# A change to a kernel

A Trainium2 kernel in raw Bass. Each change is traced through the code before it is run; then its result is given, and at the end why.

## The inputs

From the reference program:

~~~python
D_MODEL = 1024
BATCH = 1
SEQ = 512
DEPTH = 1
D_MIX = D_MODEL
D_HG = D_MIX // 2
HG_HEAD_DIM = 128
HG_HEADS = D_HG // HG_HEAD_DIM
D_RG = D_MIX - D_HG
RG_BLOCKS = 8
RG_BLOCK_DIM = D_RG // RG_BLOCKS
RG_CONV_W = 4
RG_CONV_LEFT = RG_CONV_W // 2
RG_C = 8.0
D_FF = 2816
CHUNK = 64
EPS = 1e-6
N_MOD = 9
IN_COLS = 5 * D_HG + 2 * D_RG
kernel_name = "hymba_hgrn2_rglru_macaron_adaln"
~~~

The reference program's inputs, by name, type and shape:

~~~text
x: float32 [1, 512, 1024]
c: float32 [1, 1024]
w_ada: float32 [1, 1024, 9216]
b_ada: float32 [1, 9216]
ffn1_norm: float32 [1, 1024]
ffn1_w1: float32 [1, 1024, 2816]
ffn1_w3: float32 [1, 1024, 2816]
ffn1_w2: float32 [1, 2816, 1024]
mix_norm: float32 [1, 1024]
w_in: float32 [1, 1024, 3584]
hg_lb_fwd: float32 [2, 512]
hg_lb_bwd: float32 [2, 512]
hg_out_norm: float32 [1, 128]
rg_conv_w: float32 [1, 4, 512]
rg_conv_b: float32 [1, 512]
rg_wa_fwd: float32 [1, 8, 64, 64]
rg_ba_fwd: float32 [1, 512]
rg_wx_fwd: float32 [1, 8, 64, 64]
rg_bx_fwd: float32 [1, 512]
rg_lam_fwd: float32 [1, 512]
rg_wa_bwd: float32 [1, 8, 64, 64]
rg_ba_bwd: float32 [1, 512]
rg_wx_bwd: float32 [1, 8, 64, 64]
rg_bx_bwd: float32 [1, 512]
rg_lam_bwd: float32 [1, 512]
w_out: float32 [1, 1024, 1024]
ffn2_norm: float32 [1, 1024]
ffn2_w1: float32 [1, 1024, 2816]
ffn2_w3: float32 [1, 1024, 2816]
ffn2_w2: float32 [1, 2816, 1024]
final_norm: float32 [1024]
~~~

## The kernel

This version passes the check below. Parts that the changes do not touch are left out, as marked.

~~~python
from contextlib import ExitStack
import numpy as np
import concourse.bass as bass
from concourse import mybir
F32 = mybir.dt.float32
F32R = mybir.dt.float32r
U8 = mybir.dt.uint8
ALU = mybir.AluOpType
# ... lines 9 to 14 stand in the diff
KF = FF // P
TC = T // P
HEADS = 4
RT = 4
# ... lines 19 to 21 left out
HALF_UNITS = KF // 2
PAIR_UNITS = HALF_UNITS - 4
LEVELS = (64, 32, 16, 8, 4, 2, 1)
U_FFN1 = 0
U_MIX = U_FFN1 + 3 * KF
N_Z = 28
U_OUT = U_MIX + N_Z
U_FFN2 = U_OUT + 8
# ... lines 30 to 36 left out
OUT_BLOCKS = ([(k, o) for k in range(6) for o in range(4)] + [(k, o) for k in range(5) for o in (4, 5)]
# ... lines 38 to 41 left out
COLUMNS = 32
# ... lines 43 to 51 left out
def build(nc, xt, wu, wada, c_rows, vecs_in, bd_in, consts_in, out):
    with ExitStack() as ctx:
        place = [nc.sbuf_base + (-nc.sbuf_base) % 64]
        def at(name, shape, dt, offset):
            n = int(np.prod(shape[1:])) * (1 if dt == U8 else 4)
            return nc.alloc_sbuf_tensor_at(name, shape, dt, offset=offset), offset + (n + 63) // 64 * 64
# ... lines 58 to 60 left out
        def sem(name):
            return ctx.enter_context(nc.semaphore(name))
        x = sb("x", [P, KD, T])
        h_at = place[0]
        hhi = sb("hhi", [P, KD, T], F32R)
        hlo = sb("hlo", [P, KD, T], F32R)
# ... lines 67 to 70 left out
        ident = sb("ident", [P, P])
        ones = sb("ones", [P, P])
        epst = sb("epst", [P, 1])
        cs32 = sb("cs32", [P, KD, COLUMNS])
        mods = sb("mods", [P, N_MOD * KD])
        scale = sb("scale", [P, 3 * KD])
        gates = sb("gates", [P, 3 * KD])
        rms = sb("rms", [P, TC])
        rinv = sb("rinv", [P, TC])
        tmp = sb("tmp", [P, 2, T])
# ... lines 81 to 85 left out
        arena = place[0]
# ... lines 87 to 94 left out
        sq, off = at("sq", [P, 4, T], F32, off)
        silu_sb, off = at("silu_sb", [P, T], F32, off)
        g32, off = at("g32", [P, T], F32, off)
        sq0, _ = at("sq0", [P, KD, T], F32, off)
        ada, off = at("ada", [P, 4, D], F32, off)
        rows, _ = at("rows", [P, 2, T], F32, off)
# ... lines 101 to 107 stand in the diff
        vn, off = at("vn", [P, TC, T], F32, off)
        pt, off = at("pt", [P, TC * TC, P], F32, off)
# ... lines 110 to 125 left out
        hr, _ = at("hr", [P, RT, T], F32, off - RT * (T + 4) * 4)
        gg, _ = at("gg", [P, RT, T], F32, off)
        ra, off = at("ra", [P, RT, T], F32, off)
        on, _ = at("on", [P, HEADS, T], F32, off)
# ... lines 130 to 134 left out
        psum = ctx.enter_context(nc.psum_tensor("psum", [P, 8, T], F32))
        bank = [psum[:, b, :] for b in range(8)]
        def modq(q):
            return bank[6][:, 4 + 4 * q:8 + 4 * q]
# ... lines 139 to 147 stand in the diff
        rows_done, rows_copied, rows_added = sem("rows_done"), sem("rows_copied"), sem("rows_added")
        block_summed, block_ready, cs32_zero = sem("block_summed"), sem("block_ready"), sem("cs32_zero")
        extra_loaded = [sem(f"extra_loaded{i}") for i in range(2)]
        ada_loaded = [sem(f"ada_loaded{i}") for i in range(4)]
        raw_loaded = [sem(f"raw_loaded{i}") for i in range(2)]
        hi_done, lo_done, unit_used = sem("hi_done"), sem("lo_done"), sem("unit_used")
        ones_set, cs_done, small_done = sem("ones_set"), sem("cs_done"), sem("small_done")
        ada_added, mod_ready = sem("ada_added"), sem("mod_ready")
        cols_ready = sem("cols_ready")
        c_loaded, csr_done = sem("c_loaded"), sem("csr_done")
        sq_done, sq_added, sq_used = sem("sq_done"), sem("sq_added"), sem("sq_used")
        rms_done, rinv_done = sem("rms_done"), sem("rinv_done")
        rb_done, htmp_done = sem("rb_done"), sem("htmp_done")
# ... lines 161 to 166 stand in the diff
        conv_step, xc_ready = sem("conv_step"), sem("xc_ready")
        gates_summed, gate_evac, tanh_done, a_done = sem("gates_summed"), sem("gate_evac"), sem("tanh_done"), sem("a_done")
        a2_done, one_a2, root_done = sem("a2_done"), sem("one_a2"), sem("root_done")
        rg_step, rg_scanned = sem("rg_step"), sem("rg_scanned")
        clamped, k_done, ln_done = sem("clamped"), sem("k_done"), sem("ln_done")
# ... lines 172 to 177 left out
        on_step, on_done, yrg_done, yhi_done, y_ready = (sem("on_step"), sem("on_done"), sem("yrg_done"),
                                                         sem("yhi_done"), sem("y_ready"))
        def vec(name, i=0, n=1):
            return vecs[:, VEC[name] + i:VEC[name] + i + n]
        def mod(name, i=0, n=1):
            m = MODS.index(name) * KD + i
            return mods[:, m:m + n]
        SHIFT = ("sh1", "sh2", "sh3")
        STEPS = 4 + len(LEVELS)
# ... lines 187 to 205 left out
        def _(sp_):
# ... lines 207 to 212 left out
            for q in range(BLOCKS):
# ... lines 214 to 217 left out
                if q < 2:
                    for u in range(2):
                        sp_.dma_start((raw, raw2)[q][:, u, :], wu[2 * q + u]
                                      ).then_inc((raw_loaded, extra_loaded)[q][u], 16)
            with sp_.Fori(2, N_UNITS // 2) as j:
                for s in range(2):
# ... lines 224 to 247 stand in the diff
            for k in range(8):
                if k >= 4:
# ... lines 250 to 254 left out
                    pool.dma_start(ada[:, k % 4, :], wada[bass.ds(8 * j + k, 1)].rearrange("a p n -> p (a n)")
                                   ).then_inc(ada_loaded[k % 4], 16)
# ... lines 257 to 263 stand in the diff
            def square_a(dr, ct):
                gi = RT * dr + ct
# ... lines 266 to 277 left out
        def _(act):
            def hi(j, slot):
                act.wait_ge(raw_loaded[slot], 16 if isinstance(j, int) and j == 0 else 16 * j)
                if not (isinstance(j, int) and j == 0):
                    act.wait_ge(unit_used, 2 * j + (slot - 1))
                nc.scalar.activation(whi[:, slot, :], raw[:, slot, :], ACT.Copy).then_inc(hi_done, 1)
            def hi_u(u):
# ... lines 285 to 296 stand in the diff
            def hi_extra(slot):
                act.wait_ge(extra_loaded[slot], 16)
                nc.scalar.activation(whi2[:, slot, :], raw2[:, slot, :], ACT.Copy).then_inc(hi_done, 1)
            def first_h(d):
                act.wait_ge(block_ready, 2 * (d // 2) + 1)
                act.wait_ge(htmp_done, d + 1)
                nc.scalar.activation(hhi[:, d, :], tmp[:, d % 2, :], ACT.Identity, bias=mod("sh1", d)).then_inc(hhi_done, 1)
            def rows_copy(q):
                act.wait_ge(rows_done, 2 * q + 1)
# ... lines 306 to 316 stand in the diff
                nc.scalar.activation(whi[:, slot, :], raw[:, slot, :], ACT.Copy).then_inc(hi_done, 1)
            def up_step(n, f, fp, i):
                j = (U_FFN1, U_FFN2)[n] // 2 + 2 * i + fp
                is_early = isinstance(f, int) and KF * n + f < 2
# ... lines 321 to 345 left out
            def ffn_down(n):
                norm = (1, 3)[n]
                u0 = (U_FFN1, U_FFN2)[n] + 2 * KF
# ... lines 349 to 353 left out
                for half in range(2):
                    u = u0 + HALF_UNITS * half
                    hi_u(u + 2)
                    if half:
                        for d in range(4):
                            square(norm, d)
                    with act.Fori(0, (PAIR_UNITS if half else HALF_UNITS - 1) // 2) as i:
# ... lines 361 to 372 stand in the diff
            nc.scalar.preload_act_table(ACT.Sqrt)
            for d in range(KD):
# ... lines 375 to 381 stand in the diff
            first_h(1)
            rows_copy(1)
# ... lines 384 to 390 left out
            rows_copy(3)
            for d in range(6, 8):
# ... lines 393 to 399 stand in the diff
                return bank[m % 2]
            def z_post(m):
                what, i = Z_UNITS[m]
                hi_u(U_MIX + m + 2)
                if what == "v":
# ... lines 405 to 411 stand in the diff
                    nc.scalar.activation(rxp[:, i, 2:2 + T], src, ACT.Copy).then_inc(z_evac, 1)
                elif what == "g":
                    nc.scalar.activation(sg[:, i, :], src, ACT.Tanh, scale=0.5).then_inc(z_evac, 1)
                elif what == "gate":
                    act.wait_ge(rg_scanned, RT + i + 1)
                    nc.scalar.activation(gg[:, i, :], src, ACT.Copy).then_inc(z_evac, 1)
                else:
                    if what == "q" and i >= 2:
                        act.wait_ge(qk_done, 10 * (i - 1))
                        act.wait_ge(scored, STEPS * (i - 1))
                    slot = {"f": 0, "q": 1, "b": 2}[what]
                    nc.scalar.activation(w3[:, i % 2, slot, :], src, ACT.Tanh, scale=0.5).then_inc(z_evac, 1)
            def logs(h):
                if h:
                    act.wait_ge(cum_ready, 2 * h)
                for lane in range(2):
                    c = 4 * lane + h
                    act.wait_ge(clamped, 2 * h + lane + 1)
                    nc.scalar.activation(lg[:, 517 * lane:517 * lane + T], w3[:, h % 2, 2 * lane, :], ACT.Ln,
                                         bias=lbm[:, c:c + 1], scale=omh[:, c:c + 1]).then_inc(ln_done, 1)
# ... lines 432 to 512 left out
            def o_root(h):
                act.wait_ge(osum_done, h + 1)
                nc.scalar.activation(rms[:], sums(4), ACT.Sqrt, bias=epst[:],
                                     scale=1.0 / P).then_inc(orms_done, 1)
# ... lines 517 to 519 left out
            def y_upper(k):
                if k < RT:
                    act.wait_ge(yrg_done, k + 1)
                else:
                    act.wait_ge(on_done, k - 3)
# ... lines 525 to 531 stand in the diff
            for ct in range(1, RT):
                z_post(4 + ct)
# ... lines 534 to 606 left out
            o_copy(3)
            y_upper(6)
# ... lines 609 to 621 stand in the diff
        def _(dve):
            def lo(j, slot):
                dve.wait_ge(hi_done, 2 * j + (slot + 1))
                nc.vector.tensor_tensor(wlo[:, slot, :], raw[:, slot, :], whi[:, slot, :],
                                        ALU.subtract).then_inc(lo_done, 1)
            def lo_u(u):
                if u < N_UNITS:
                    lo(u // 2, u % 2)
# ... lines 630 to 669 left out
            def first_lower(d):
                dve.wait_ge(hhi_done, d + 1)
                nc.vector.scalar_tensor_tensor(hlo[:, d, :], tmp[:, d % 2, :], mod("sh1", d), hhi[:, d, :], ALU.add,
                                               ALU.subtract).then_inc(hlo_done, 1)
            def lower_extra(slot):
                dve.wait_ge(hi_done, 3 + slot)
                nc.vector.tensor_tensor(wlo2[:, slot, :], raw2[:, slot, :], whi2[:, slot, :], ALU.subtract
                                        ).then_inc(lo_done, 1)
# ... lines 678 to 696 stand in the diff
                after_first = not (isinstance(f, int) and KF * n + f == 0)
                if after_first:
                    lo(j + 1, 0)
                for k in ks[0:2]:
# ... lines 701 to 714 left out
            def update(n, d, src):
                if n == 1:
                    dve.wait_ge(unit_used, U_OUT + max(OUT_BLOCKS.index((KD - 1, d)) // 8 + 1, 5 + (d > 1)))
                else:
                    dve.wait_ge(unit_used, (U_FFN1, U_FFN2)[n // 2] + 2 * KF + HALF_UNITS
# ... lines 720 to 725 stand in the diff
                nc.vector.tensor_scalar(gates[:, KD * n:KD * n + KD], mod(g, 0, KD), (0.5, 1.0, 0.5)[n], None,
                                        ALU.mult).then_inc(cols_ready, 1)
                if sc:
                    nc.vector.scalar_tensor_tensor(scale[:, KD * (n + 1):KD * (n + 2)], mod(sc, 0, KD), 1.0,
                                                   vec(f"norm{n + 1}", 0, KD), ALU.add, ALU.mult).then_inc(cols_ready, 1)
            def ffn_down(n):
                branch, u0 = (0, 2)[n], (U_FFN1, U_FFN2)[n] + 2 * KF
                columns(branch)
                dve.wait_ge(cols_ready, (2, 5)[n])
                for half in range(2):
# ... lines 736 to 739 left out
                    if half:
                        for d in range(4):
                            update(branch, d, bank[4 + d])
                    with dve.Fori(0, (PAIR_UNITS if half else HALF_UNITS - 1) // 2) as i:
# ... lines 744 to 755 stand in the diff
            dve.wait_ge(vecs_loaded, 32)
            chain = [0]
# ... lines 758 to 822 left out
                mod_rows(i + 1)
            with dve.Fori(8, KF // 2) as i:
# ... lines 825 to 831 stand in the diff
            conv = [0]
# ... lines 833 to 868 left out
            def z_post(m):
                what, i = Z_UNITS[m]
                lo_u(U_MIX + m + 2)
                if what in "qg":
                    dst = w3[:, i % 2, 1, :] if what == "q" else sg[:, i, :]
                    dve.wait_ge(z_evac, EVACS[m])
                    nc.vector.scalar_tensor_tensor(dst, dst, 1.0, bank[m % 2], ALU.add, ALU.mult).then_inc(zq_done, 1)
                if what in "fb":
                    t = w3[:, i % 2, 2 * "fb".index(what), :]
                    dve.wait_ge(z_evac, EVACS[m])
                    nc.vector.tensor_scalar(t, t, TANH_MIN, None, ALU.max).then_inc(clamped, 1)
# ... lines 880 to 963 left out
            def y_lower(k):
# ... lines 965 to 971 stand in the diff
                convolve(m - 2)
            dve.wait_ge(mix_loaded, 48)
            nc.vector.tensor_copy(masks[:].rearrange("p a t -> p (a t)"), mask_f).then_inc(masks_set, 1)
            z_post(6)
# ... lines 976 to 1071 left out
            rms_inverse(3, orms_done, orinv_done)
            o_norm(3)
            lo_u(U_OUT + 5)
# ... lines 1075 to 1097 stand in the diff
                a, b = up[:, slot, col:col + P], low[:, slot, col:col + P]
                nc.tensor.matmul(dst, a, rhi, start=start, stop=False)
                nc.tensor.matmul(dst, a, rlo, start=False, stop=False)
                return nc.tensor.matmul(dst, b, rhi, start=False, stop=stop)
# ... lines 1102 to 1118 stand in the diff
                    if not (isinstance(f, int) and f < 2) or n:
                        pe.wait_ge((silu_done, gate_prod)[s], f + (KF * n - 1))
                    for k in range(KD):
                        ins = three(bank[2 * s + fp], s, k * P, hhi[:, k, :], hlo[:, k, :], k == 0, k == KD - 1)
                    ins.then_inc(unit_used, 1)
            def down_unit(half, slot, rhs, first, last, wait_for):
                wait_for()
                for t in range(2):
# ... lines 1127 to 1133 stand in the diff
            def ffn_down(n):
                u0 = (U_FFN1, U_FFN2)[n] + 2 * KF
                for half in range(2):
                    u = u0 + HALF_UNITS * half
                    def wait_for(u=u, half=half):
                        pe.wait_ge(lo_done, u + 1)
                        if half == 0:
                            pe.wait_ge(glo_done, KF * n + 2)
                            pe.wait_ge(mod_ready, N_MOD - 2)
# ... lines 1143 to 1149 stand in the diff
                                pe.wait_ge(lo_done, 2 * i + (v + 1))
                                if half == 0:
                                    pe.wait_ge(glo_done, 4 * i + (KF * n + 4 + 2 * s))
                            down_unit(half, v % 2, rhs_of(4 * i + (2 + 2 * s)), False, False, wait_in)
                    if half == 0:
                        for s in range(2):
                            v = u + HALF_UNITS - 2 + s
                            def wait_last(v=v, s=s):
# ... lines 1158 to 1194 stand in the diff
                                           start=True, stop=True)
                return ins
            def norm_rb(n):
                pe.wait_ge(rinv_done, n + 1)
                spread_roots(rb(n)).then_inc(rb_done, 1)
            pe.wait_ge(vecs_loaded, 32)
            pe.wait_ge(ones_set, 2)
            def block_rows(q, r):
# ... lines 1203 to 1205 left out
                for g in range(4):
                    k = 4 * r + g
                    pe.wait_ge(first_loaded[4 * q + k // 2], 16)
                    at_ = slice(COLUMNS * g, COLUMNS * g + COLUMNS)
# ... lines 1210 to 1267 left out
                first_unit(u, range(6, 8))
            with pe.Fori(1, KF // 2) as i:
# ... lines 1270 to 1291 stand in the diff
                else:
                    if part == 0 and m >= 4:
                        pe.wait_ge(z_evac, EVACS[m - 2])
                        if Z_UNITS[m - 2] in QG_COUNT:
# ... lines 1296 to 1304 stand in the diff
                z_half(m, 1)
            def gate_sums(dr, ct):
                gi = RT * dr + ct
                pe.wait_ge(xc_ready, ct + 1)
                pe.wait_ge(mix_loaded, 48)
# ... lines 1310 to 1316 stand in the diff
                ins.then_inc(gates_summed, 1)
            def scores(h, s):
# ... lines 1319 to 1323 left out
                dst = bank[4 + (STEPS * h + s) % 2]
# ... lines 1325 to 1369 left out
            def out_blocks(first, behind):
                for n in range(first, behind):
                    k, o = OUT_BLOCKS[n]
                    u = U_OUT + n // 8
                    if n % 8 == 0:
                        pe.wait_ge(lo_done, u + 1)
                    if n == 0:
                        pe.wait_ge(z_evac, EVACS[-1])
# ... lines 1378 to 1391 stand in the diff
            for r in range(HEADS):
# ... lines 1393 to 1415 left out
            pv(3)
            out_blocks(24, 26)
# ... lines 1418 to 1434 stand in the diff
    return b[k, o].reshape(-1, 8, P, P).transpose(0, 2, 1, 3).reshape(-1, P, UNIT)
def _col_units(w):
# ... lines 1437 to 1492 left out
~~~

## The check

Each version is built for the chip and then run in the instruction-level simulator with its race detector on. The run must end, and the outputs must be finite and agree with the reference within bounds. A version can fail by a data race, a semaphore race, a deadlock, NaN or inf, wrong values, a read of memory that it has not written, or a refusal by the build. The simulator fills memory that was never written with NaN and refuses most reads of bytes that still belong to an earlier tile.

## Change 1, to the kernel above

~~~diff
--- before.py
+++ after.py
@@ -9,6 +9,7 @@
 ACT = mybir.ActivationFunctionType
 P = 128
 T = 512
+HT = T // 2
 D = 1024
 FF = 2816
 KD = D // P
@@ -101,7 +102,7 @@
         off += 4 * D
         csr, off = at("csr", [P, D], F32, off)
         modt, off = at("modt", [P, KD], F32, off)
-        outt, _ = at("outt", [P, KD, T], F32, arena)
+        outt, _ = at("outt", [P, KD, T], F32, h_at)
         yhi, _ = at("yhi", [P, KD, T], F32R, h_at)
         ylo, _ = at("ylo", [P, KD, T], F32R, h_at + KD * T * 4)
         off = arena
@@ -139,9 +140,32 @@
         def of_block(t, q):
             return t[:, 0:2 * KD].rearrange("p (m d) -> p m d", m=2)[:, :, 2 * q:2 * q + 2]
         def sums(n):
-            return bank[(6, 6, 0, 6, 7)[n]][:, 0:TC]
+            return bank[6 if n == 0 else 7][:, 0:TC]
         def rb(n):
-            return bank[(7, 7, 1, 7, 7)[n]]
+            return bank[7]
+        def cols(hf):
+            return slice(hf * HT, hf * HT + HT)
+        def half_sums(n, hf):
+            return bank[((6, 7), (0, 3), (6, 7))[n - 1][hf]][:, 0:2]
+        def half_rb(n, hf):
+            return bank[((6, 7), (1, 4), (6, 7))[n - 1][hf]][:, 0:HT]
+        def half_out(n, d, hf):
+            return bank[((4, 5, 3, 4), (6, 7, 5, 6), (4, 5, 3, 4))[n - 1][2 * hf + d - 6]][:, 0:HT]
+        V_BANK = (2, 5, 3, 4)
+        def squares_at(n):
+            return KD + 10 * (n - 1)
+        def added_at(n):
+            return (4, 7, 9)[n - 1]
+        def used_at(n):
+            return 3 + 4 * (n - 1)
+        def roots_at(n):
+            return 1 + 2 * (n - 1)
+        def x_at(n, d, hf=0):
+            return 10 * (n - 1) + d + 1 + 2 * hf
+        def tile_at(n, d, hf):
+            if n == 1:
+                return KD + (d + 5 if d >= 4 else d + 1 + 4 * hf)
+            return KD + 12 + d + 1 + KD * hf
         vecs_loaded, mix_loaded = sem("vecs_loaded"), sem("mix_loaded")
         x_loaded = [sem(f"x_loaded{i}") for i in range(4)]
         first_loaded = [sem(f"first_loaded{i}") for i in range(4 * BLOCKS)]
@@ -161,6 +185,7 @@
         hhi_done, hlo_done = sem("hhi_done"), sem("hlo_done")
         zq_done, gelu_done = sem("zq_done"), sem("gelu_done")
         silu_done, gate_prod, ghi_done, glo_done = sem("silu_done"), sem("gate_prod"), sem("ghi_done"), sem("glo_done")
+        half_done, x_part = sem("half_done"), sem("x_part")
         x_ready, out_ready, stored = sem("x_ready"), sem("out_ready"), sem("stored")
         masks_set = sem("masks_set")
         v_copied, z_evac, rxp_zero = sem("v_copied"), sem("z_evac"), sem("rxp_zero")
@@ -224,24 +249,22 @@
                     sp_.wait_ge(lo_done, 2 * j + (s - 1))
                     sp_.dma_start(raw[:, s, :], wu[bass.ds(2 * j + s, 1)].rearrange("a p n -> p (a n)")
                                   ).then_inc(raw_loaded[s], 16)
-            for d in range(KD):
-                sp_.wait_ge(out_ready, d + 1)
-                sp_.dma_start(out[d * P:(d + 1) * P, :], outt[:, d, :]).then_inc(stored, 16)
-            sp_.wait_ge(stored, 16 * KD)
+            for hf in range(2):
+                for d in range(KD):
+                    sp_.wait_ge(out_ready, KD * hf + d + 1)
+                    sp_.dma_start(out[d * P:(d + 1) * P, cols(hf)], outt[:, d, cols(hf)]).then_inc(stored, 16)
+            sp_.wait_ge(stored, 16 * 2 * KD)
         @block.gpsimd
         def _(pool):
             def add_squares(n, part):
                 if part == 0:
-                    pool.wait_ge(sq_done, KD * n + 4)
+                    pool.wait_ge(sq_done, squares_at(n) + 4)
                     nc.gpsimd.tensor_tensor(sq[:, 0:2, :], sq[:, 0:2, :], sq[:, 2:4, :], ALU.add).then_inc(sq_added, 1)
-                    pool.wait_ge(sq_added, 4 * n + 1)
+                    pool.wait_ge(sq_added, added_at(n) + 1)
                     nc.gpsimd.tensor_tensor(sq[:, 0, :], sq[:, 0, :], sq[:, 1, :], ALU.add).then_inc(sq_added, 1)
-                else:
-                    pool.wait_ge(sq_done, KD * n + 6)
+                elif n != 2:
+                    pool.wait_ge(sq_done, squares_at(n) + 6)
                     nc.gpsimd.tensor_tensor(sq[:, 0, :], sq[:, 0, :], sq[:, 1, :], ALU.add).then_inc(sq_added, 1)
-                    pool.wait_ge(sq_done, KD * n + 7)
-                    pool.wait_ge(sq_added, 4 * n + 3)
-                    nc.gpsimd.tensor_tensor(sq[:, 0, :], sq[:, 0, :], sq[:, 2, :], ALU.add).then_inc(sq_added, 1)
             pool.wait_ge(sq_used, 3)
             pool.wait_ge(first_loaded[-1], 16)
             pool.dma_start(csr[:], c_rows).then_inc(c_loaded, 16)
@@ -257,7 +280,7 @@
             add_squares(1, 0)
             add_squares(1, 1)
             pool.wait_ge(unit_used, U_MIX)
-            pool.wait_ge(sq_used, 3 * 2)
+            pool.wait_ge(sq_used, used_at(2))
             pool.dma_start(bd[:], bd_in).then_inc(mix_loaded, 16)
             pool.dma_start(mask_f, consts_in[:, P + T:P + T + 7 * P]).then_inc(mix_loaded, 16)
             pool.dma_start(resets[:], consts_in[:, P:P + T]).then_inc(mix_loaded, 16)
@@ -285,12 +308,19 @@
                 if u < N_UNITS:
                     hi(u // 2, u % 2)
             def square(n, d):
-                act.wait_ge(x_ready, KD * (n - 1) + d + 1)
-                act.wait_ge(sq_used, 3 * n + (d >= 4))
+                act.wait_ge(x_ready, x_at(n, d))
+                act.wait_ge(sq_used, used_at(n) + (d >= 4))
                 nc.scalar.activation(sq[:, d % 4, :], x[:, d, :], ACT.Square).then_inc(sq_done, 1)
-            def root(n):
-                act.wait_ge(sq_used, 3 * (n + 1))
-                nc.scalar.activation(rms[:], sums(n), ACT.Sqrt, bias=epst[:], scale=1.0 / D).then_inc(rms_done, 1)
+            def square_half(n, d, hf):
+                act.wait_ge(x_ready, x_at(n, d, hf))
+                nc.scalar.activation(sq[:, d % 4, cols(hf)], x[:, d, cols(hf)], ACT.Square).then_inc(sq_done, 1)
+            def root_half(n, hf):
+                act.wait_ge(sq_used, used_at(n) + 3 + hf)
+                nc.scalar.activation(rms[:, 2 * hf:2 * hf + 2], half_sums(n, hf), ACT.Sqrt, bias=epst[:],
+                                     scale=1.0 / D).then_inc(rms_done, 1)
+            def first_root():
+                act.wait_ge(sq_used, 3)
+                nc.scalar.activation(rms[:], sums(0), ACT.Sqrt, bias=epst[:], scale=1.0 / D).then_inc(rms_done, 1)
             def first_square(d):
                 act.wait_ge(x_loaded[d // 2], 16)
                 nc.scalar.activation(sq0[:, d, :], x[:, d, :], ACT.Square).then_inc(sq_done, 1)
@@ -306,11 +336,34 @@
                 if q >= 2:
                     act.wait_ge(block_summed, q - 1)
                 nc.scalar.activation(rows[:, q % 2, :], bank[4], ACT.Copy).then_inc(rows_copied, 1)
-            def h_upper(n):
-                for d in range(KD):
-                    act.wait_ge(htmp_done, KD * n + d + 1)
-                    nc.scalar.activation(hhi[:, d, :], tmp[:, d % 2, :], ACT.Identity,
-                                         bias=mod(SHIFT[n], d)).then_inc(hhi_done, 1)
+            def h_upper(n, d, hf):
+                act.wait_ge(htmp_done, tile_at(n, d, hf))
+                at_ = slice(0, T) if n == 1 and d >= 4 else cols(hf)
+                nc.scalar.activation(hhi[:, d, at_], tmp[:, d % 2, at_], ACT.Identity,
+                                     bias=mod(SHIFT[n], d)).then_inc(hhi_done, 1)
+            def turn(n, u):
+                for d in (6, 7):
+                    square_half(n, d, 0)
+                root_half(n, 0)
+                if n < 3:
+                    hi_u(u)
+                square_half(n, 6, 1)
+                if n < 3:
+                    for d in range(3):
+                        h_upper(n, d, 0)
+                square_half(n, 7, 1)
+                if n < 3:
+                    h_upper(n, 3, 0)
+                    hi_u(u + 1)
+                root_half(n, 1)
+                if n == 2:
+                    for d in range(4, KD):
+                        h_upper(n, d, 0)
+                if n < 3:
+                    for d in range(KD):
+                        h_upper(n, d, 1)
+                        if n == 1 and d == 4:
+                            hi_u(u + 2)
             def hi_second(slot):
                 act.wait_ge(raw_loaded[slot], 32)
                 act.wait_ge(unit_used, slot + 1)
@@ -361,12 +414,10 @@
                         for s in range(2):
                             v = u + 3 + s
                             hi(i + v // 2, v % 2)
-                for d in range(4, KD):
-                    if d < 7:
-                        hi_u(u + PAIR_UNITS + d - 2)
+                for d in (4, 5):
+                    hi_u(u + PAIR_UNITS + d - 2)
                     square(norm, d)
-                root(norm)
-                hi_u(u + HALF_UNITS + 1)
+                turn(norm, u + HALF_UNITS)
             act.wait_ge(vecs_loaded, 32)
             act.wait_ge(cs32_zero, 1)
             nc.scalar.activation(cs32[:, :, 0], vec("c", 0, 8), ACT.Silu).then_inc(cs_done, 1)
@@ -375,7 +426,7 @@
                 first_square(d)
             act.wait_ge(ones_set, 2)
             rows_copy(0)
-            root(0)
+            first_root()
             hi(0, 0)
             hi(0, 1)
             first_h(0)
@@ -393,7 +444,6 @@
                 first_h(d)
             ffn_up(0)
             ffn_down(0)
-            h_upper(1)
             zi = {u: m for m, u in enumerate(Z_UNITS)}
             def z_bank(m):
                 act.wait_ge(unit_used, U_MIX + m + 1)
@@ -405,7 +455,7 @@
                     if i == 3:
                         act.wait_ge(unit_used, U_MIX + m + 1)
                         for c in range(TC):
-                            nc.scalar.activation(vn[:, c, :], bank[2 + c], ACT.Copy, scale=0.5).then_inc(v_copied, 1)
+                            nc.scalar.activation(vn[:, c, :], bank[V_BANK[c]], ACT.Copy, scale=0.5).then_inc(v_copied, 1)
                     return
                 src = z_bank(m)
                 if what == "rx":
@@ -525,7 +575,7 @@
                 act.wait_ge(unit_used, U_OUT)
                 src = hr[:, k, :] if k < RT else on[:, k - RT, :]
                 nc.scalar.activation(yhi[:, k, :], src, ACT.Copy).then_inc(yhi_done, 1)
-            for m in range(5):
+            for m in range(1, 5):
                 z_post(m)
             act.wait_ge(small_done, 2)
             gate_post(0, 0)
@@ -609,13 +659,11 @@
             o_root(3)
             hi_u(U_OUT + 5)
             y_upper(7)
-            for d in range(KD):
-                if d in (0, 2, 4):
+            for d in range(6):
+                if d in (0, 2):
                     hi_u(U_OUT + 6 + d // 2)
                 square(2, d)
-            root(2)
-            hi_u(U_OUT + 9)
-            h_upper(2)
+            turn(2, U_OUT + 8)
             ffn_up(1)
             ffn_down(1)
         @block.vector
@@ -678,19 +726,58 @@
             def rms_inverse(n, done, r_done):
                 dve.wait_ge(done, n + 1)
                 nc.vector.reciprocal(rinv[:], rms[:]).then_inc(r_done, 1)
-            def h_split(n):
-                dve.wait_ge(rb_done, n + 1)
-                dve.wait_ge(cols_ready, 2 * n)
+            def inverse_half(n, hf):
+                dve.wait_ge(rms_done, roots_at(n) + hf + 1)
+                nc.vector.reciprocal(rinv[:, 2 * hf:2 * hf + 2], rms[:, 2 * hf:2 * hf + 2]).then_inc(rinv_done, 1)
+            def h_scaled(n, d, hf):
+                if d == 0:
+                    dve.wait_ge(rb_done, roots_at(n) + hf + 1)
+                    dve.wait_ge(cols_ready, 2 * n)
+                if d >= 2:
+                    dve.wait_ge(hlo_done, tile_at(n, d - 2, 1 if n == 1 and d >= 4 else hf))
+                by = scale[:, KD * n + d:KD * n + d + 1]
+                if n == 1 and d >= 4:
+                    two = [t.rearrange("p (h t) -> p h t", h=2) for t in (tmp[:, d % 2, :], x[:, d, :])]
+                    nc.vector.scalar_tensor_tensor(two[0], two[1], by, psum[:, 6:8, 0:HT], ALU.mult, ALU.mult
+                                                   ).then_inc(htmp_done, 1)
+                else:
+                    nc.vector.scalar_tensor_tensor(tmp[:, d % 2, cols(hf)], x[:, d, cols(hf)], by, half_rb(n, hf), ALU.mult,
+                                                   ALU.mult).then_inc(htmp_done, 1)
+            def h_lower(n, d, hf):
+                dve.wait_ge(hhi_done, tile_at(n, d, hf))
+                at_ = slice(0, T) if n == 1 and d >= 4 else cols(hf)
+                nc.vector.scalar_tensor_tensor(hlo[:, d, at_], tmp[:, d % 2, at_], mod(SHIFT[n], d), hhi[:, d, at_], ALU.add,
+                                               ALU.subtract).then_inc(hlo_done, 1)
+            def turn(n, branch, u):
+                update_half(branch, 6, 0)
+                update_half(branch, 7, 0)
+                inverse_half(n, 0)
+                update_half(branch, 6, 1)
+                h_scaled(n, 0, 0)
+                h_scaled(n, 1, 0)
+                lo_u(u)
+                h_lower(n, 0, 0)
+                h_scaled(n, 2, 0)
+                h_lower(n, 1, 0)
+                update_half(branch, 7, 1)
+                h_scaled(n, 3, 0)
+                h_lower(n, 2, 0)
+                h_lower(n, 3, 0)
+                inverse_half(n, 1)
+                lo_u(u + 1)
+                if n == 2:
+                    for d in range(4, KD + 1):
+                        if d < KD:
+                            h_scaled(n, d, 0)
+                        if d > 4:
+                            h_lower(n, d - 1, 0)
                 for d in range(KD + 1):
+                    if n == 1 and d == 6:
+                        lo_u(u + 2)
                     if d < KD:
-                        if d >= 2:
-                            dve.wait_ge(hlo_done, KD * n + d - 1)
-                        nc.vector.scalar_tensor_tensor(tmp[:, d % 2, :], x[:, d, :], scale[:, KD * n + d:KD * n + d + 1],
-                                                       rb(n), ALU.mult, ALU.mult).then_inc(htmp_done, 1)
+                        h_scaled(n, d, 1)
                     if d:
-                        dve.wait_ge(hhi_done, KD * n + d)
-                        nc.vector.scalar_tensor_tensor(hlo[:, d - 1, :], tmp[:, (d - 1) % 2, :], mod(SHIFT[n], d - 1),
-                                                       hhi[:, d - 1, :], ALU.add, ALU.subtract).then_inc(hlo_done, 1)
+                        h_lower(n, d - 1, 1)
             def up_step(n, f, fp, i, mod_j=None):
                 j = (U_FFN1, U_FFN2)[n] // 2 + 2 * i + fp
                 ks = range(4 * fp, 4 * fp + 4) if mod_j is not None else ()
@@ -720,6 +807,21 @@
                                 + (0 if d < 4 else PAIR_UNITS + d - 3))
                 nc.vector.scalar_tensor_tensor(x[:, d, :], src, gates[:, KD * n + d:KD * n + d + 1], x[:, d, :],
                                                ALU.mult, ALU.add).then_inc(x_ready, 1)
+            def update_part(n, d):
+                dve.wait_ge(unit_used, (U_FFN1, U_FFN2)[n // 2] + 2 * KF + HALF_UNITS + PAIR_UNITS)
+                nc.vector.scalar_tensor_tensor(x[:, d, :], bank[d - 4], gates[:, KD * n + d:KD * n + d + 1], x[:, d, :],
+                                               ALU.mult, ALU.add).then_inc(x_part, 1)
+            def update_half(n, d, hf):
+                if hf == 0:
+                    dve.wait_ge(half_done, 2 * n + d - 5)
+                elif n == 1:
+                    dve.wait_ge(unit_used, U_OUT + d + 1)
+                else:
+                    dve.wait_ge(unit_used, (U_FFN1, U_FFN2)[n // 2] + 2 * KF + HALF_UNITS + PAIR_UNITS + d - 3)
+                if n != 1:
+                    dve.wait_ge(x_part, n + d - 5)
+                nc.vector.scalar_tensor_tensor(x[:, d, cols(hf)], half_out(n + 1, d, hf), gates[:, KD * n + d:KD * n + d + 1],
+                                               x[:, d, cols(hf)], ALU.mult, ALU.add).then_inc(x_ready, 1)
             def columns(n):
                 g, sc = ("g1", "g2", "g3")[n], ("sc2", "sc3")[n] if n < 2 else None
                 dve.wait_ge(mod_ready, N_MOD - 2)
@@ -744,12 +846,13 @@
                         for s in range(2):
                             v = u + 3 + s
                             lo(i + v // 2, v % 2)
-                for d in range(4, KD):
-                    if d < 7:
-                        lo_u(u + PAIR_UNITS + d - 2)
+                update_part(branch, 6)
+                update_part(branch, 7)
+                for d in (4, 5):
+                    lo_u(u + PAIR_UNITS + d - 2)
                     update(branch, d, bank[d - 4])
-                rms_inverse((1, 3)[n], rms_done, rinv_done)
-                lo_u(u + HALF_UNITS + 1)
+                if n == 0:
+                    turn(1, 0, u + HALF_UNITS)
             nc.vector.memset(ones[:], 1.0).then_inc(ones_set, 1)
             nc.vector.memset(epst[:], EPS).then_inc(ones_set, 1)
             nc.vector.memset(cs32[:], 0.0).then_inc(cs32_zero, 1)
@@ -825,7 +928,6 @@
                 for fp in range(2):
                     up_step(0, 2 * i + fp, fp, i)
             ffn_down(0)
-            h_split(1)
             zi = {u: m for m, u in enumerate(Z_UNITS)}
             nc.vector.memset(rxp[:, :, 0:2], 0.0).then_inc(rxp_zero, 1)
             nc.vector.memset(rxp[:, :, 2 + T:4 + T], 0.0).then_inc(rxp_zero, 1)
@@ -965,7 +1067,6 @@
                 dve.wait_ge(yhi_done, k + 1)
                 src = hr[:, k, :] if k < RT else on[:, k - RT, :]
                 nc.vector.tensor_tensor(ylo[:, k, :], src, yhi[:, k, :], ALU.subtract).then_inc(y_ready, 1)
-            z_post(0)
             z_post(1)
             for m in range(2, 6):
                 z_post(m)
@@ -1075,23 +1176,34 @@
             y_lower(7)
             columns(1)
             dve.wait_ge(cols_ready, 4)
-            for d in range(KD):
-                if d in (0, 4, 7):
-                    lo_u(U_OUT + (6 if d == 0 else 7 if d == 4 else 8))
+            for d in range(6):
+                if d in (0, 4):
+                    lo_u(U_OUT + 6 + d // 4)
                 update(1, d, bank[d])
-            rms_inverse(2, rms_done, rinv_done)
-            lo_u(U_OUT + 9)
-            h_split(2)
+            turn(2, 1, U_OUT + 8)
             for fp in range(2):
                 up_step(1, fp, fp, 0)
             with dve.Fori(1, KF // 2) as i:
                 for fp in range(2):
                     up_step(1, 2 * i + fp, fp, i)
             ffn_down(1)
-            dve.wait_ge(rb_done, 4)
+            def final(d, hf):
+                if d == 0:
+                    dve.wait_ge(rb_done, roots_at(3) + hf + 1)
+                nc.vector.scalar_tensor_tensor(outt[:, d, cols(hf)], x[:, d, cols(hf)], vec("norm3", d), half_rb(3, hf),
+                                               ALU.mult, ALU.mult).then_inc(out_ready, 1)
+            update_half(2, 6, 0)
+            update_half(2, 7, 0)
+            inverse_half(3, 0)
+            update_half(2, 6, 1)
+            for d in range(6):
+                final(d, 0)
+            update_half(2, 7, 1)
+            final(6, 0)
+            final(7, 0)
+            inverse_half(3, 1)
             for d in range(KD):
-                nc.vector.scalar_tensor_tensor(outt[:, d, :], x[:, d, :], vec("norm3", d), rb(3), ALU.mult,
-                                               ALU.mult).then_inc(out_ready, 1)
+                final(d, 1)
         @block.tensor
         def _(pe):
             def three(dst, slot, col, rhi, rlo, start, stop, up=whi, low=wlo):
@@ -1102,17 +1214,23 @@
             def up_step(n, f, fp, i):
                 j = (U_FFN1, U_FFN2)[n] // 2 + 2 * i + fp
                 if isinstance(f, int) and f == 0:
-                    for t in range(KD + 2):
-                        for s, k in ((0, t), (1, t - 2)):
-                            if not 0 <= k < KD:
-                                continue
-                            if k == 0:
-                                pe.wait_ge(lo_done, 2 * j + 1 + s)
-                            if s == 0:
-                                pe.wait_ge(hlo_done, KD * (0, 2)[n] + k + 1)
-                            ins = three(bank[2 * s], s, k * P, hhi[:, k, :], hlo[:, k, :], k == 0, k == KD - 1)
-                            if k == KD - 1:
-                                ins.then_inc(unit_used, 1)
+                    for hf in range(2):
+                        for t in range(KD + 4):
+                            for s, k in ((0, t), (1, t - 4)):
+                                if not 0 <= k < KD:
+                                    continue
+                                if k == 0:
+                                    pe.wait_ge(lo_done, 2 * j + 1 + s)
+                                if s == 0:
+                                    pe.wait_ge(hlo_done, tile_at(2, k, hf))
+                                ins = three(bank[2 * s][:, cols(hf)], s, k * P, hhi[:, k, cols(hf)], hlo[:, k, cols(hf)],
+                                            k == 0, k == KD - 1)
+                                if hf and k == KD - 1:
+                                    ins.then_inc(unit_used, 1)
+                            if hf == 0 and t == 2:
+                                half_sums_of(2, 1)
+                            if hf == 0 and t == 5:
+                                half_rb_of(2, 1)
                     return
                 for s in range(2):
                     pe.wait_ge(lo_done, 2 * j + (s + 1))
@@ -1127,7 +1245,7 @@
                     rhi, rlo = rhs(t)
                     for d in range(4):
                         ins = three(bank[(4, 0)[half] + d], slot, (4 * t + d) * P, rhi, rlo, first and t == 0,
-                                    last and t == 1)
+                                    last and t == 1 and (half == 0 or d >= 2))
                 ins.then_inc(unit_used, 1)
             def rhs_of(k):
                 return lambda t: tuple(g[:, bass.ds(k + t, 1), :].rearrange("p a t -> p (a t)") for g in (ghi, glo))
@@ -1143,7 +1261,7 @@
                         else:
                             pe.wait_ge(glo_done, KF * n + KF)
                     down_unit(half, u % 2, rhs_of(0), True, False, wait_for)
-                    with pe.Fori(0, (PAIR_UNITS - 1 if half else HALF_UNITS - 3) // 2) as i:
+                    with pe.Fori(0, (PAIR_UNITS - 3 if half else HALF_UNITS - 3) // 2) as i:
                         for s in range(2):
                             v = u + 1 + s
                             def wait_in(v=v, s=s, half=half):
@@ -1158,37 +1276,74 @@
                                 pe.wait_ge(lo_done, v + 1)
                                 pe.wait_ge(glo_done, KF * n + KF - 2 + 2 * s)
                             down_unit(0, v % 2, rhs_of(KF - 4 + 2 * s), False, s == 1, wait_last)
-                norm_sums((1, 3)[n], 0)
-                for d in range(4):
-                    v = u0 + HALF_UNITS + PAIR_UNITS + d
-                    pe.wait_ge(lo_done, v + 1)
+                for s in range(2):
+                    v = u0 + HALF_UNITS + PAIR_UNITS - 2 + s
+                    def wait_pair(v=v):
+                        pe.wait_ge(lo_done, v + 1)
+                    down_unit(1, v % 2, rhs_of(2 * PAIR_UNITS - 4 + 2 * s), False, s == 1, wait_pair)
+                norm = (1, 3)[n]
+                def unit_of(d):
+                    return u0 + HALF_UNITS + PAIR_UNITS + d - 4
+                def last_blocks(d, hf, ks):
+                    v = unit_of(d)
+                    if (d, hf) == (7, 1):
+                        pe.wait_ge(x_ready, x_at(norm, 6))
+                    for k in ks:
+                        rhi, rlo = (r[:, cols(hf)] for r in rhs_of(KF - 8 + k)(0))
+                        ins = three(half_out(norm, d, hf), v % 2, k * P, rhi, rlo, k == 0, k == 7)
+                    return ins
+                for d in (4, 5):
+                    pe.wait_ge(lo_done, unit_of(d) + 1)
                     for k in range(8):
                         rhi, rlo = rhs_of(KF - 8 + k)(0)
-                        ins = three(bank[d], v % 2, k * P, rhi, rlo, False, k == 7)
+                        ins = three(bank[d - 4], unit_of(d) % 2, k * P, rhi, rlo, False, k == 7)
                     ins.then_inc(unit_used, 1)
+                    if d == 4:
+                        norm_sums(norm, 0)
+                for d in (6, 7):
+                    pe.wait_ge(lo_done, unit_of(d) + 1)
+                    last_blocks(d, 0, range(8)).then_inc(half_done, 1)
+                    if d == 6:
+                        norm_sums(norm, 1)
+                last_blocks(6, 1, range(4))
+                half_sums_of(norm, 0)
+                last_blocks(6, 1, range(4, 8)).then_inc(unit_used, 1)
+                last_blocks(7, 1, range(2))
+                half_rb_of(norm, 0)
+                last_blocks(7, 1, range(2, 8)).then_inc(unit_used, 1)
             def norm_sums(n, part):
-                if part == 0 and n:
-                    pe.wait_ge(x_ready, KD * (n - 1) + 4)
-                if part < 2:
-                    pe.wait_ge(sq_added, 4 * n + 2 + 2 * part)
+                if part == 0:
+                    pe.wait_ge(x_ready, x_at(n, 3))
+                    if n != 2:
+                        pe.wait_ge(x_part, n + 1)
+                both = n == 2 and part
+                if both:
+                    pe.wait_ge(sq_done, squares_at(n) + 6)
                 else:
-                    pe.wait_ge(sq_done, KD * n + 8)
-                slot = (0, 0, 3)[part]
-                for c in range(TC):
-                    ins = nc.tensor.matmul(sums(n)[:, c:c + 1], sq[:, slot, c * P:(c + 1) * P], ones[:, 0:1],
-                                           start=(part == 0 and c == 0), stop=(part == 2), skip_group_check=True)
+                    pe.wait_ge(sq_added, added_at(n) + 2 + part)
+                for slot in range(2 if both else 1):
+                    for c in range(TC):
+                        ins = nc.tensor.matmul(half_sums(n, c // 2)[:, c % 2:c % 2 + 1], sq[:, slot, c * P:(c + 1) * P],
+                                               ones[:, 0:1], start=(part == 0 and c % 2 == 0), stop=False,
+                                               skip_group_check=True)
                 ins.then_inc(sq_used, 1)
+            def half_sums_of(n, hf):
+                pe.wait_ge(sq_done, squares_at(n) + 8 + 2 * hf)
+                for slot in (2, 3):
+                    for c in (2 * hf, 2 * hf + 1):
+                        ins = nc.tensor.matmul(half_sums(n, hf)[:, c % 2:c % 2 + 1], sq[:, slot, c * P:(c + 1) * P], ones[:, 0:1],
+                                               start=False, stop=(slot == 3), skip_group_check=True)
+                ins.then_inc(sq_used, 1)
+            def half_rb_of(n, hf):
+                pe.wait_ge(rinv_done, roots_at(n) + hf + 1)
+                for c in range(2):
+                    i = 2 * hf + c
+                    ins = nc.tensor.matmul(half_rb(n, hf)[:, c * P:(c + 1) * P], rinv[:, i:i + 1].broadcast_to([P, P]), ident[:],
+                                           start=True, stop=True)
+                ins.then_inc(rb_done, 1)
             def keep_busy(b, n):
                 for _ in range(n):
                     nc.tensor.matmul(bank[b][:, 0:P], ident[:], ones[:], start=True, stop=True)
-            def norm_turn(n, b):
-                norm_sums(n, 1)
-                keep_busy(b, 3)
-                norm_sums(n, 2)
-                keep_busy(b, 5)
-                norm_rb(n)
-                if n < 3:
-                    keep_busy(b, 11)
             def spread_roots(dst):
                 for c in range(TC):
                     ins = nc.tensor.matmul(dst[:, c * P:(c + 1) * P], rinv[:, c:c + 1].broadcast_to([P, P]), ident[:],
@@ -1270,22 +1425,18 @@
                 for fp in range(2):
                     up_step(0, 2 * i + fp, fp, i)
             ffn_down(0)
-            norm_turn(1, 5)
             zi = {u: m for m, u in enumerate(Z_UNITS)}
-            def z_half(m, part):
+            def z_half(m, part, hf=0):
                 u = U_MIX + m
                 what, i = Z_UNITS[m]
                 if part == 0:
                     pe.wait_ge(lo_done, u + 1)
                 if what == "v":
                     k = 2 * i + part
-                    if i == 0:
-                        pe.wait_ge(hlo_done, KD + k + 1)
-                    elif part == 0:
-                        pe.wait_ge(hlo_done, KD + 2 * i + 2)
+                    pe.wait_ge(hlo_done, tile_at(1, k, hf))
                     a, b = (w[:, u % 2, part * T:(part + 1) * T] for w in (whi, wlo))
-                    for c in range(TC):
-                        dst, cc = bank[2 + c], slice(c * P, (c + 1) * P)
+                    for c in range(TC) if i >= 2 else (2 * hf, 2 * hf + 1):
+                        dst, cc = bank[V_BANK[c]], slice(c * P, (c + 1) * P)
                         nc.tensor.matmul(dst, hhi[:, k, cc], a, start=(k == 0), stop=False)
                         nc.tensor.matmul(dst, hhi[:, k, cc], b, start=False, stop=False)
                         ins = nc.tensor.matmul(dst, hlo[:, k, cc], a, start=False, stop=(k == KD - 1))
@@ -1296,9 +1447,9 @@
                             pe.wait_ge(zq_done, QG_COUNT[Z_UNITS[m - 2]])
                     for k in range(4 * part, 4 * part + 4):
                         if m == 2:
-                            pe.wait_ge(hlo_done, KD + k + 1)
+                            pe.wait_ge(hlo_done, tile_at(1, k, 1))
                         ins = three(bank[m % 2], u % 2, k * P, hhi[:, k, :], hlo[:, k, :], k == 0, k == KD - 1)
-                if part == 1:
+                if part == 1 and (m >= 2 or hf):
                     ins.then_inc(unit_used, 1)
             def z_unit(m):
                 z_half(m, 0)
@@ -1310,7 +1461,7 @@
                 if gi:
                     pe.wait_ge(gate_evac, 2 * (gi - (dr and ct > 0)))
                 if dr:
-                    pe.wait_ge(v_copied, 2)
+                    pe.wait_ge(v_copied, TC)
                 for w in range(2):
                     ins = nc.tensor.matmul(bank[gate_bank(dr, ct) + w], bd[:, 2 * dr + w, ct, :], xc[:, ct, :],
                                            start=True, stop=True)
@@ -1378,14 +1529,19 @@
                         pe.wait_ge(gate_evac, 16)
                     if n == OUT_BLOCKS.index((0, 4)):
                         evac_wait(pe, 3, STEPS - 1)
-                    if n == OUT_BLOCKS.index((0, 6)):
-                        pe.wait_ge(on_done, HEADS)
                     if o == 0:
                         pe.wait_ge(y_ready, k + 1)
                     ins = three(bank[o], u % 2, n % 8 * P, yhi[:, k, :], ylo[:, k, :], k == 0, k == KD - 1)
                     if n % 8 == 7:
                         ins.then_inc(unit_used, 1)
-            for m in range(13):
+            z_half(0, 0)
+            half_sums_of(1, 1)
+            z_half(0, 1)
+            half_rb_of(1, 1)
+            for m, hf in ((1, 0), (0, 1), (1, 1)):
+                for part in range(2):
+                    z_half(m, part, hf)
+            for m in range(2, 13):
                 z_unit(m)
                 if 4 <= m < 8:
                     gate_sums(0, m - 4)
@@ -1418,17 +1574,35 @@
             o_sums(3)
             out_blocks(26, 28)
             o_rb(3)
-            out_blocks(28, 58)
+            out_blocks(28, 48)
+            pe.wait_ge(on_done, HEADS)
+            def last_blocks(o, hf, ks):
+                if hf:
+                    pe.wait_ge(x_ready, x_at(2, o - 1))
+                for k in ks:
+                    ins = three(half_out(2, o, hf), o % 2, k * P, yhi[:, k, cols(hf)], ylo[:, k, cols(hf)], k == 0, k == KD - 1)
+                return ins
+            for o in (6, 7):
+                pe.wait_ge(lo_done, U_OUT + o + 1)
+                last_blocks(o, 0, range(KD)).then_inc(half_done, 1)
             norm_sums(2, 0)
-            out_blocks(58, 64)
-            norm_turn(2, 2)
+            norm_sums(2, 1)
+            last_blocks(6, 1, range(4))
+            half_sums_of(2, 0)
+            last_blocks(6, 1, range(4, KD)).then_inc(unit_used, 1)
+            last_blocks(7, 1, range(2))
+            half_rb_of(2, 0)
+            last_blocks(7, 1, range(2, KD)).then_inc(unit_used, 1)
             for fp in range(2):
                 up_step(1, fp, fp, 0)
             with pe.Fori(1, KF // 2) as i:
                 for fp in range(2):
                     up_step(1, 2 * i + fp, fp, i)
             ffn_down(1)
-            norm_turn(3, 5)
+            keep_busy(2, 4)
+            half_sums_of(3, 1)
+            keep_busy(2, 4)
+            half_rb_of(3, 1)
 def _block_units(w, blocks):
     b = w.reshape(-1, P, KD, P).transpose(0, 2, 1, 3)
     k, o = (np.array(v) for v in zip(*blocks))
~~~

### Trace

**Step 1, the hunks in order.**
- Constants: `HT = 256`. `outt` moves from `arena` to `h_at`, over `hhi`.
- Helpers: half columns, `half_sums`, `half_rb`, `half_out`, `V_BANK = (2, 5, 3, 4)` and the count functions. New semaphores `half_done`, `x_part`.
- SP: 16 half stores. Pool: new `sq_added` and `sq_done` bases; norm 2 omits its part 1.
- ACT: `square_half`, `root_half`, per-tile `h_upper`, `turn`; `z_post(0)` goes.
- DVE: `h_scaled`, `h_lower`, `turn`, `update_part`, `update_half`, `final`; `z_post(0)` goes.
- PE: half-column `up_step`, `last_blocks`, `half_sums_of`, `half_rb_of`, split v units, `v_copied` raised to TC; `norm_turn` goes.

**Step 2, counts.** Each norm from 1 on makes six full squares and four halves, so `squares_at` is 8, 18, 28. `x_ready` also rises by 10: d=0..5, then (6,0)=7, (7,0)=8, (6,1)=9, (7,1)=10, exactly `x_at`. `sq_used` rises by 4 (two `norm_sums`, two `half_sums_of`) from 3: 3, 7, 11. `sq_added` starts at 4, adds 3, 2, 3: bases 4, 7, 9. `roots_at` 1, 3, 5 matches two roots each. Norm 1 makes 4+4+4 tiles, reaching 20; norm 2 starts at `KD + 12` = 20. `half_done` targets are 1,2 / 3,4 / 5,6; `x_part` targets 1,2 / 3,4. All agree.

**Step 3, units of the second down half.** With KF=22, HALF_UNITS=11, PAIR_UNITS=7. PE runs unit u, then 2 trips of 2, then 2 pairs: 7 units, with rhs k up to 9 and then 10..13. The last blocks use 14..21. `u + HALF_UNITS` is U_MIX in FFN 1. ACT splits up to u+8 in the loop, u+9 and u+10 at d=4,5, then U_MIX, U_MIX+1 and U_MIX+2 in `turn`. Removing `z_post(0)` removes only the U_MIX+2 split, now at `if n == 1 and d == 4` on ACT and `d == 6` on DVE.

**Step 4, PSUM reuse in FFN down.** Is bank 4 free for (6,0)? It held d=0. `norm_sums(norm, 0)` precedes it on PE and waits `x_at(n, 3)` (banks 4..7 read) and `x_part >= n + 1` (banks 2, 3 read). Then (6,0) goes to 4, (7,0) to 5, (6,1) to 3, (7,1) to 4 again. The last waits `x_at(norm, 6)`, the read of bank 4. Sums live in 6 and 7, untouched by any other start until `half_rb_of`, which waits for `rinv_done`, after the root read them. The Trainium skill's PSUM page says a start clears bits over the whole bank, not data; c=0 and c=2 are in different banks, and each bank starts once.

**Step 5, could the turn for norm 1 deadlock?** DVE updates (6,0),(7,0); ACT squares them; PE, after four blocks of (6,1), sums them (`sq_done` 16); ACT roots at `sq_used` 6; DVE inverts. PE finishes (6,1), runs two blocks of (7,1), and spreads. DVE updates (6,1), scales 0 and 1, and needs `lo_u(U_MIX)`; ACT issues `hi_u(u)` once unit u+9 is used, which (6,1) grants. ACT squares (6,1), then uppers 0..2; DVE's lower 0 and scale 2 feed the third. DVE updates (7,1) before scale 3, as ACT's order wants. `root_half(1,1)` needs `sq_used` 7, from `half_sums_of(1, 1)` after `z_half(0, 0)`, whose tile and lo are ready. DVE inverts, then `lo_u(u + 1)`. PE's (1,0) needs that lo and tiles 11,12, available. `hi_u(U_MIX+2)` needs unit 0 used, which (0,1) signals after tiles 13,14. It drains.

**Step 6, v banks.** Hf 0 writes 2 and 5; bank 5 was read by `update_half(0,7,0)`, earlier on DVE than tile 9. Hf 1 writes 3 and 4 after tile 13, which follows `update_half(0,7,1)`. Each bank starts at k=0 only. `gate_sums` now waits for all four copies, covering bank 3 being third. Scores' own waits are left out; its banks 4 and 5 stay within the old set.

**Step 7, the merged read.** For n=1, d>=4, `psum[:, 6:8, 0:HT]` is one PSUM input spanning both spreads. Bank 6 survives since later writes before these reads end go to 7, 0 and 2..5. `tmp` reuse waits for `hlo_done` at `tile_at(1, d - 2, 1)`: d=4 waits 15, d=5 waits 16. Shapes are [P,2,256] on all three.

**Step 8, output projection.** `last_blocks` takes block k of unit U_OUT+o for o=6,7, consistent with stopping `out_blocks` at 48; the tail of `OUT_BLOCKS` is left out. (6,1) uses bank 5 after `x_at(2, 5)`; (7,1) uses 6 after `x_at(2, 6)`. Banks 6,7 follow `on_done`. Sums in 0 and 3 wait `x_at(2, 3)`; spreads in 1 and 4 follow those reads.

Does `hhi` overwrite `yhi`, same bytes, while PE still reads (7,1)? `h_upper(2, d, 0)` writes columns 0..255, while PE reads `yhi[:, k, cols(hf)]` with hf=1, columns 256..511. The hf 0 reads ended before `half_done`. Hf 1 writes follow `root_half(2, 1)`, after the last unit. The bytes are disjoint; `ylo` behaves likewise.

**Step 9, `up_step(1, 0)`.** Hf 0 of bank 0 begins after tile 21, hence after the root read it. At t=2 the sums go to bank 3, at t=5 the spread to bank 4; DVE tiles 4..7 of hf 0 use bank 1, so nothing waits in a circle. Hf 1's start clears bits of bank 0 or 2, but hf 0 is complete there and its data stay. Only hf 1 signals `unit_used`.

**Step 10, the tail and same-engine reads.** `final` writes `outt` over `hhi`, last read before FFN 2's down units. `out_ready` order is 0..7 of hf 0, then hf 1; SP waits `KD * hf + d + 1` and 256 in all. The vector page warns that DRAIN does not protect same-engine reads; `update_half` waits `x_part`, and scaled or final reads follow root, spread and `rb_done`, downstream of `x_ready`. `keep_busy(2, 4)` writes bank 2, already read.

**Step 11, forecast.** No fault emerged. The riskiest access is `hhi` over live `yhi`, closed by `cols(hf)` with the `half_done` wait. Remaining risk lies in lines left out, such as hidden users of the altered counts. A pass is forecast.

Verdict before the run: it passes the check (chance of passing: 82 in 100).

### Result

The version passed the check.

## Why change 1 passed

A near version failed with a data race:

~~~text
PsumBankConflict: PSUM bank conflict (core 0): PE WRITE(psum) and the earlier DVE READ(psum) both use PSUM bank 3, partitions 0-31, and nothing orders them: the earlier instruction is DVE instruction #807 and engine PE is only synchronized with DVE instructions through #806.
[cut]
~~~

From that version to this one:

~~~diff
--- before.py
+++ after.py
@@ -1600,7 +1600,7 @@
                     up_step(1, 2 * i + fp, fp, i)
             ffn_down(1)
-            keep_busy(3, 4)
+            keep_busy(2, 4)
             half_sums_of(3, 1)
-            keep_busy(3, 4)
+            keep_busy(2, 4)
             half_rb_of(3, 1)
 def _block_units(w, blocks):
~~~

The fragile place is the filler in the tail, `keep_busy(2, 4)`, which writes a PSUM bank with no wait of its own. Bank 2 was last read by `update_part(branch, 6)`, whose source is `bank[d - 4]`. That read raises `x_part`, and PE already waited for `pe.wait_ge(x_part, n + 1)` in `norm_sums(3, 0)`: a target of 4, which all four partial updates must meet.

The near version wrote bank 3. There `half_out(3, 6, 1)` is bank 3, read by `update_half(2, 6, 1)`. Before the first filler PE's latest DVE waits are `x_at(norm, 6)`, the update of (6,0), and the `rinv_done` wait in `half_rb_of(norm, 0)`, met by `inverse_half(3, 0)`. DVE issues `update_half(2, 6, 1)` right after that inverse. This fits the message: synchronized through #806, bank 3 read by #807. Likely #806 is the inverse and #807 that update; the message names neither.

The second filler follows `half_sums_of(3, 1)`, whose `sq_done` wait of 38 comes after that update, so only the first call was exposed. The rule is in the message and the Trainium skill's PSUM page: accesses by two engines to one bank and quadrant must be ordered.

The trace in hindsight. Step 4 decided it: `x_part >= n + 1` before the sums means that bank 2 has been read. Step 10 then says of the filler only "already read", and names no line; step 4 supplies the line. The trace did not ask which other banks were still being read there, and step 11 put the greatest risk in `hhi` over `yhi`.

Recounted against the code: targets 16, 18 and 38 for `sq_done`, tiles 9, 13 and 21, and 256 for `stored`.

Steps 6, 8 and 11 leaned in part on lines left out: the waits of the scores, the tail of `OUT_BLOCKS`, and unseen users of the counts. The pass settles those doubts for the simulator; a run on a chip was not run.

To carry over. When filler matmuls are added in a pipelined tail, find the last reader of the bank they overwrite and the wait that PE has already passed which covers that reader; a wait on an earlier instruction of the same engine does not cover the next one.
